# A change to a kernel

A Trainium2 kernel in Tile. Each change is traced through the code before it is run; then its result is given, and at the end why.

## The inputs

From the reference program:

~~~python
D_MODEL = 1024
BATCH = 1
SEQ = 2048
DEPTH = 1
GRID_W = 64
CTX_LEN = 256
NA_HEADS = 8
NA_HEAD_DIM = 64
NA_WIDTH = NA_HEADS * NA_HEAD_DIM
NA_WIN_ROWS = 8
NA_WIN_COLS = 16
RW_HEADS = 8
RW_HEAD_DIM = 64
RW_WIDTH = RW_HEADS * RW_HEAD_DIM
MIX_WIDTH = NA_WIDTH + RW_WIDTH
DECAY_LORA = 64
AAA_LORA = 64
GATE_LORA = 128
RW_PROJ = 3 * RW_WIDTH + 2 * DECAY_LORA + AAA_LORA + GATE_LORA
IN_PROJ = 3 * NA_WIDTH + RW_PROJ
D_FF = -(-8 * D_MODEL // (3 * 256)) * 256
NORM_EPS = 1e-6
RW_GN_EPS = 64e-5
kernel_name = 'hybrid_na_rwkv7_prefix_dit_layer'
_first_inputs = setup_inputs
~~~

The reference program's inputs, by name, type and shape:

~~~text
x: float32 [1, 2048, 1024]
c: float32 [1, 1024]
ctx: float32 [1, 256, 1024]
c_ctx: float32 [1024]
norm1_g: float32 [1, 1024]
norm2_g: float32 [1, 1024]
w_ada: float32 [1, 1024, 6144]
b_ada: float32 [1, 6144]
w_in: float32 [1, 1024, 3392]
na_q_g: float32 [1, 64]
na_k_g: float32 [1, 64]
na_rpb: float32 [1, 8, 15, 31]
rw_mu_prev: float32 [1, 1856]
rw_mu_next: float32 [1, 1856]
rw_w0: float32 [1, 2, 512]
rw_w_up: float32 [1, 2, 64, 512]
rw_a0: float32 [1, 2, 512]
rw_a_up: float32 [1, 2, 64, 512]
rw_g_up: float32 [1, 128, 512]
rw_k_k: float32 [1, 512]
rw_k_a: float32 [1, 512]
rw_r_k: float32 [1, 8, 64]
rw_ln_g: float32 [1, 512]
rw_ln_b: float32 [1, 512]
w_out: float32 [1, 1024, 1024]
ffn_w_in: float32 [1, 1024, 5632]
ffn_w_out: float32 [1, 2816, 1024]
~~~

## The kernel

This version passes the check below. Parts that the changes do not touch are left out, as marked.

~~~python
import math
import math
from contextlib import ExitStack
import numpy as np
import concourse.bass as bass
import concourse.tile as tile
from concourse import mybir
from concourse.masks import make_identity
F32 = mybir.dt.float32
F32R = mybir.dt.float32r
AF = mybir.ActivationFunctionType
ALU = mybir.AluOpType
AX = mybir.AxisListType
PSUM = bass.MemoryType.PSUM
DRAM = bass.MemoryType.DRAM
P = 128
T = 2048
L = 256
# ... lines 19 to 22 left out
HD = 64
# ... lines 24 to 34 left out
def setup(k, ctx, tc, I):
    nc = tc.nc
    k.tc, k.nc, k.I = tc, nc, I
    k.const = ctx.enter_context(tc.tile_pool(name="const", bufs=1))
# ... lines 39 to 41 left out
    k.ident = k.const.tile([P, P], F32, name="ident")
# ... lines 43 to 61 left out
def phase1(k):
    tc, nc, I = k.tc, k.nc, k.I
    with ExitStack() as ctx:
# ... lines 65 to 70 left out
        pt = ctx.enter_context(tc.tile_pool(name="pt", bufs=2, space=PSUM))
# ... lines 72 to 85 left out
        def load_u(b):
            t0, n = blocks[b]
            src = I["x"] if b < 4 else I["ctx"]
# ... lines 89 to 102 left out
        def make_u(b):
            n = blocks[b][1]
            st = 0 if b < 4 else 1
            for kk in range(KD):
# ... lines 107 to 110 left out
                nc.scalar.activation(uf[:, :n], tp[:, :n], AF.Identity, scale=s1[:, st, kk:kk + 1],
                                     bias=b1[:, st, kk:kk + 1])
# ... lines 113 to 116 left out
        for kk in range(KD):
# ... lines 118 to 173 left out
        class CM:
# ... lines 175 to 178 left out
            def block(s, b):
# ... lines 180 to 188 left out
                if s.prev:
                    pb, po, pacc = s.prev
# ... lines 191 to 247 left out
        nc.vector.tensor_scalar(nkk, vcol(k, "kk", 0, 4), -1.0, None, op0=ALU.mult)
# ... lines 249 to 363 left out
        builds = Jobs(load_build, work_build, 1)
        pmod = pm.tile([P, 512], F32, tag="pmod", name="pmod")
        ada_acc = []
        def load_ada(g, kk):
            wt = k.wp.tile([P, 512], F32, tag="w", name="wada2")
            nc.sync.dma_start(out=wt, in_=I["w_ada"][kk * P:(kk + 1) * P, 2048 + g * 512:2560 + g * 512])
# ... lines 370 to 383 left out
        def load_group(c0):
            ws = []
            for i in range(0, KD, 2):
                raw = k.rw.tile([P, 2, 256], F32, tag="raw", name="rawt")
                nc.sync.dma_start(out=raw, in_=w_in[i * P:(i + 2) * P, c0:c0 + 256].rearrange("(k p) c -> p k c", p=P))
                for j in range(2):
                    w = k.wp.tile([P, 2, 256], F32R, tag="w", name="wt")
                    nc.scalar.activation(w[:, 0, :], raw[:, j, :], AF.Copy)
# ... lines 392 to 394 left out
        def group(c0, ws, bs, post, beside=lambda: None):
            for b in bs:
                for j in range(0, blocks[b][1] // P, 2):
# ... lines 398 to 406 left out
                    post(acc, tok0(b) + j * P, c0 % 512)
                    beside()
        def store_grid(dst, pattern, rows, **sizes):
            v = dst[L:TT] if dst.shape[0] == TT else dst
            v = v.rearrange(pattern, **sizes)
            def f(t, c, o):
                for e in range(2):
                    if t < L:
                        nc.sync.dma_start(out=dst[t + e * P:t + (e + 1) * P, c:c + 256], in_=o[:, 256 * e:256 * e + 256])
                        continue
                    r = (t - L) // 64 + 2 * e
                    for i in range(2):
                        nc.sync.dma_start(out=v[(r + i) // rows, (r + i) % rows][..., c:c + 256],
                                          in_=o[64 * i:64 * i + 64, 256 * e:256 * e + 256])
            return f
        def post_copy(store):
            def f(acc, t, c):
                o = k.t2.tile([P, 512], F32, tag="t2", name="cp")
                nc.scalar.activation(o, acc, AF.Copy)
                store(t, c, o)
            return f
        def post_norm(store):
            def f(acc, t, c):
# ... lines 430 to 432 left out
                nc.vector.tensor_reduce(ss, o.rearrange("p (h d) -> p h d", h=8), axis=AX.X, op=ALU.add)
                nc.vector.tensor_scalar(ss, ss, 1.0 / HD, 1e-6, op0=ALU.mult, op1=ALU.add)
                nc.gpsimd.tensor_tensor(ss, ss, mhalf[:, 0:8], op=ALU.pow)
                nc.vector.tensor_tensor(o.rearrange("p (h d) -> p h d", h=8), acc.rearrange("p (h d) -> p h d", h=8),
                                        ss[:, :, None].to_broadcast([P, 8, HD]), op=ALU.mult)
# ... lines 438 to 446 left out
        def ctx_group(c0, post):
            ws = load_group(c0)
            return lambda: group(c0, ws, [4], post)
# ... lines 450 to 467 left out
        def beside():
            count[0] += 1
            if count[0] % 2:
                builds.run(1)
# ... lines 472 to 492 left out
        for hp, (c0, post) in enumerate(((512, p_k), (768, p_k), (1024, p_v), (0, p_q))):
            tile_(key(hp))
            tile_(rec(hp))
            group(c0, load_group(c0), [0, 1, 2, 3], post, beside)
            tile_(val(hp))
        group(256, load_group(256), [0, 1, 2, 3], p_q, beside)
        tile_(CM(*CG))
        run_deferred(True)
        while builds.todo or builds.ready:
            builds.run(1)
        run_deferred(True)
        nc.vector.tensor_tensor(k.modc, pmod[:, 0:32], vcol(k, "bada", 16, 32), op=ALU.add)
        for i_, o in ((0, 0), (1, 24)):
            tp = pt.tile([P, 512], F32, tag="tp", name="gtp")
            nc.tensor.transpose(tp[0:8, 0:P], k.modc[:, o:o + 8], k.ident)
            g8 = sp.tile([8, P], F32, tag="g8", name="g8", bufs=1)
            nc.vector.tensor_copy(g8, tp[0:8, 0:P])
            nc.sync.dma_start(out=k.d_gate[i_:i_ + 1, :].rearrange("o (k p) -> (o k) p", p=P), in_=g8)
# ... lines 511 to 526 stand in the diff
            new = lambda n: ctx.enter_context(k.tc.tile_pool(name=n, bufs=1))
            new("gap1").tile([P, GAP[0]], F32, name="gap1")
            s.ab = new("ab2")
            new("gap2").tile([P, GAP[1]], F32, name="gap2")
            s.at = new("at2")
            yield from s.stages()
# ... lines 533 to 577 stand in the diff
            transposes(kr, z[0], 2)
            yield "run", ("ACT", -0.3)
            nc.scalar.activation(kc, z[0][:, 0:L], AF.Copy)
# ... lines 581 to 587 stand in the diff
                n1, n2 = 2 * S.nk, 2 * S.nk + 4
                sg = at.tile([P, 12, P], F32, tag="sg", name="sg")
                nc.sync.dma_start(out=sg[:, 0:n1], in_=k.d_k[L + 256 * S.g0:L + 256 * (S.g0 + S.nk), cs].rearrange(
                    "(j p) n -> p j n", p=P))
                nc.sync.dma_start(out=sg[:, n1:n2],
# ... lines 593 to 601 stand in the diff
                    yield "run", ("PE", 0.44)
                    transposes(sg[:, i:n1], z[0], min(4, n1 - i))
                    yield "run", ("ACT", -0.52)
                    nc.scalar.activation(S.ks[:, i * P:min(i + 4, n1) * P], z[0][:, 0:min(4, n1 - i) * P], AF.Copy)
                    yield "put", z[0]
                z = []
# ... lines 608 to 676 stand in the diff
        for n in range(64):
            m, b = divmod(n, 4)
            yield "wait", ("operands", m)
            S, at = s.stage[m], s.ab
            nk = S.nk
# ... lines 682 to 705 stand in the diff
NU = 17
SHIFT = 1
NS = 18
def setup2(k):
# ... lines 710 to 716 stand in the diff
    banks = [(0.0, b) for b in banks]
    live = [[0.0, i, g, next(g), 0.0] for i, g in enumerate(streams)]
    while live:
        best, moved = None, False
        for e in list(live):
            while e[3] is not None and e[3][0] != "run":
                op, *args = e[3]
                if op == "post":
                    when[args[0]] = e[0]
                elif op == "put":
                    banks.extend((max(e[0], e[4]), b) for b in args)
                elif op == "get" and len(banks) >= args[1]:
                    banks.sort(key=lambda b: b[0])
                    for t, b in banks[:args[1]]:
                        e[0] = max(e[0], t)
                        args[0].append(b)
                    del banks[:args[1]]
                elif op == "wait" and all(v in when for v in args):
                    e[0] = max([e[0]] + [when[v] for v in args])
                else:
                    break
                e[3] = next(e[2], None)
                moved = True
            if e[3] is None:
                live.remove(e)
            elif e[3][0] == "run":
                key = (max(e[0], free.get(e[3][1][0], 0.0)), e[0] + LATE[e[1]], e[1])
                if best is None or key < best[0]:
                    best = (key, e)
        if best is None:
            assert moved or not live, [e[3] for e in live]
            continue
        e = best[1]
        t0 = e[0]
        for eng, us in e[3][1:]:
            t = max(t0, free.get(eng, 0.0)) if eng != "DMA" else t0
            if eng != "DMA":
                free[eng] = t + abs(us)
            e[4] = t + abs(us) + HOP
            if us > 0:
                e[0] = max(e[0], t + us + HOP)
        e[3] = next(e[2], None)
def phase2(k):
    tc, nc, I = k.tc, k.nc, k.I
    with ExitStack() as ctx:
# ... lines 762 to 768 left out
        ps = [ctx.enter_context(tc.tile_pool(name=f"ps{i}", bufs=1, space=PSUM)) for i in range(8)]
        banks = [ps[4 + i].tile([P, 512], F32, name=f"bank{i}") for i in range(2)]
        pch = [ps[6 + g].tile([P, 2, 4, 64], F32, name=f"pch{g}") for g in range(2)]
        H = (slice(0, 64), slice(64, 128))
# ... lines 773 to 776 left out
        for hf in range(2):
            for dd in range(2):
                for h in range(2):
                    isk = hf != h
                    for m, v in ((0, maskI[H[hf], h, dd]), (1, maskS[H[hf], dd])):
                        if m and not isk:
                            continue
                        base, row, col = 0, -1, 1
                        if dd and isk:
                            base, row = base - 63, 1
                        if dd and not m:
                            base, col = base + 63, -1
                        nc.gpsimd.affine_select(out=v, in_=v, compare_op=ALU.is_gt if m else ALU.is_ge, fill=0.0,
                                                base=base, pattern=[[col, 64]], channel_multiplier=row)
# ... lines 791 to 799 left out
        def builds(w):
            for s in range(NS):
                for hp in (w, w + 2):
                    yield from build(s, hp, w)
        def build(s, hp, w):
            G, j0 = s // 2, 4 * (s % 2)
            u = units[(4 * s + hp + SHIFT) % NU]
            if G > 1:
                yield "wait", ("chain", 2 * G - 3, 0), ("chain", 2 * G - 3, 1)
            if 4 * s + hp >= NU:
                yield "wait", ("chain", (4 * s + hp - NU) // 4, (4 * s + hp - NU) % 4 // 2)
# ... lines 811 to 814 left out
            src = k.d_b[hp, s]
            for h in range(2):
                if s > 1:
                    nc.sync.dma_start(out=u.ga[H[h], h:3:2 - h], in_=src[H[h], 0:512].rearrange(
                        "p (x j t) -> p x j t", x=2, j=4))
                else:
                    nc.sync.dma_start(out=u.ga[H[h], h], in_=src[H[h], 0:256].rearrange("p (j t) -> p j t", j=4))
            bk = bp.tile([P, 4, 128], F32, tag=f"bk{w}", name="bk", bufs=2)
            nc.sync.dma_start(out=bk, in_=src[:, 512:1024].rearrange("p (j t) -> p j t", j=4))
            yield "run", ("DMA", 3.0)
            N = 128 if s > 1 else 64
            for h in range(2):
                z = []
                yield "get", z, 1
                yield "run", ("PE", 1.0)
                gp = z[0].rearrange("p (j t) -> p j t", j=4)
                for j in range(4):
                    nc.tensor.matmul(gp[:, j, 0:N], bk[H[h], j], u.ga[H[h], h:3:2 - h, j, :] if s > 1 else
                                     u.ga[H[h], h, j, :], start=True, stop=True)
                yield "run", ("ACT", -0.43), ("DVE", -0.34)
                ko = H[1 - h]
                for i in range(2):
                    p0 = slice(64 * h + 32 * i, 64 * h + 32 * i + 32)
                    nc.scalar.activation(lx[p0, hp, j0:j0 + 4, 0:64 - 32 * i], gp[p0, :, 32 * i:64], AF.Copy)
                dc = "p (d c) t -> p d c t"
                nc.vector.tensor_tensor(u.ga[ko, h].rearrange(dc, d=2), gp[ko, :, 0:64].rearrange(dc, d=2),
                                        maskS[ko, :, None, :].to_broadcast([64, 2, 2, 64]), op=ALU.mult)
                if s > 1:
                    yield "run", ("DVE", -0.34)
                    nc.vector.tensor_tensor(u.gb[:, h].rearrange(dc, d=2), gp[:, :, 64:128].rearrange(dc, d=2),
                                            maskI[:, h, :, None, :].to_broadcast([P, 2, 2, 64]), op=ALU.mult)
                yield "put", z[0]
            yield "post", ("built", s, hp)
        def lates(g):
            for m in range(2 * NS):
                s, c = divmod(m, 2)
                if m > 1:
                    yield "wait", ("chunk", m - 2, g)
                bk = bl.tile([P, 2, 2, P], F32, tag="bkl", name="bkl")
                for q in range(2):
                    nc.sync.dma_start(out=bk[:, q], in_=k.d_b[2 * g + q, s, :, 512:1024].rearrange(
                        "p (d c x) -> c p d x", d=2, c=2)[c])
                yield "run", ("DMA", 3.0)
                z = []
                yield "get", z, 1
                yield "run", ("PE", 0.45)
                for q in range(2):
                    for dd in range(2):
                        nc.tensor.transpose(z[0][:, (2 * q + dd) * P:(2 * q + dd + 1) * P], bk[:, q, dd], k.ident)
                tt = TT_[m, g] = tp.tile([P, 2, 2, P], F32, tag=f"tt{g}", name="tt", bufs=2)
                yield "run", ("ACT", -0.52)
                nc.scalar.activation(tt.rearrange("p q d x -> p (q d x)"), z[0], AF.Copy)
                yield "put", z[0]
                yield "post", ("late", m, g)
        def inverses():
            for s in range(NS // 2):
                yield ("wait",) + tuple(("built", 2 * s + e, hp) for e in range(2) for hp in range(4))
# ... lines 872 to 892 left out
                for q in range(4, 32, 4):
                    m, n = q, 32 - q
                    yield "run", ("DVE", 0.2 + 9 * m * n / 960)
                    tv = tmp[:, :4 * m * n].rearrange("p (a b c) -> p a b c", a=m, c=4)
                    rv = red[:, :m * n].rearrange("p (a b) -> p a b", a=m)
                    nc.vector.tensor_tensor(tv, x[:, 0:m, None, q:q + 4].to_broadcast([P, m, n, 4]),
                                            x[:, q:q + 4, q:32].rearrange("p c b -> p b c")[:, None].to_broadcast(
                                                [P, m, n, 4]), op=ALU.mult)
                    nc.vector.tensor_reduce(rv, tv, axis=AX.X, op=ALU.add)
                    nc.vector.tensor_tensor(x[:, 0:m, q:32], x[:, 0:m, q:32], rv, op=ALU.add)
                yield "run", ("DVE", 2.4)
# ... lines 904 to 908 left out
                for h in range(2):
                    p0 = slice(64 * h + 32, 64 * h + 64)
                    for i in range(2):
                        nc.scalar.activation(lx[p0, 2 * i:2 * i + 2, :, 32:64], lx[p0, 2 * i:2 * i + 2, :, 0:32], AF.Copy)
                    nc.gpsimd.memset(lx[p0, :, :, 0:32], 0.0)
                fs = cp.tile([P, 32, 32], F32, tag="lu", name="fs")
                for i in range(2):
# ... lines 916 to 918 left out
                    yield "run", ("PE", 0.7)
# ... lines 920 to 927 left out
                    yield "run", ("PE", 1.0)
# ... lines 929 to 936 left out
                    yield "post", ("inv", s, 2 * i)
                    yield "post", ("inv", s, 2 * i + 1)
        def load_v(m):
            s, c = divmod(m, 2)
            zv = ZV[m] = ch.tile([P, 2, 2, 256], F32, tag="zv", name="zv", bufs=2)
            for h in range(2):
                for dd in range(2):
                    t0 = toks(s)[dd] + 64 * (1 - c if dd else c)
                    nc.sync.dma_start(out=zv[H[1 - h], h, dd, :], in_=k.d_vs[t0:t0 + 64, 256 * h:256 * h + 256])
        def store_y(m):
            s, c = divmod(m, 2)
            zv = ZV.pop(m)
            for h in range(2):
                for dd in range(2):
                    t0 = toks(s)[dd] + 64 * (1 - c if dd else c) - L
                    nc.sync.dma_start(out=k.d_y[dd][t0:t0 + 64, 256 * h:256 * h + 256], in_=zv[H[h], h, dd, :])
        def chains(g):
            z = ch.tile([P, 2, 2, 64], F32, tag=f"z{g}", name="z0", bufs=2)
            nc.gpsimd.memset(z, 0.0)
            if g:
                load_v(0)
                yield "post", ("values", 0)
            yield "run", ("DMA", 2.2)
            for s in range(NS):
                yield "wait", ("inv", s // 2, 2 * g + 1)
                us = [U.pop((s, 2 * g + q)) for q in range(2)]
                for c in range(2):
                    m = 2 * s + c
                    yield "wait", ("values", m), ("late", m, g)
                    if g and m + 1 < 2 * NS:
                        load_v(m + 1)
                        yield "post", ("values", m + 1)
                    z = yield from chain(s, c, g, z, us)
                    yield "post", ("chunk", m, g)
                yield "post", ("chain", s, g)
        dq = [(dd, q) for dd in range(2) for q in range(2)]
        kept = []
        def chain(s, c, g, z, us):
            lx, j0 = LX[s // 2], 4 * (s % 2)
            zv = ZV[2 * s + c]
            tt = TT_.pop((2 * s + c, g))
            rp, up_ = pch[g][:, 0], pch[g][:, 1]
            gs = slice(P * g, P * g + P)
            def slot(h, dd, q):
                return zv[:, h, dd, P * g + 64 * q:P * g + 64 * q + 64]
            def keep():
                for h, copy in ((0, nc.scalar.copy), (1, nc.vector.tensor_copy)):
                    copy(zv[H[h], h, :, gs], up_[H[h]].rearrange("p (d q) n -> p d (q n)", d=2))
            yield "run", ("ACT", 0.27), ("DVE", 0.2)
            nc.scalar.activation(zv[H[0], 0, :, gs], z[H[0]].rearrange("p d q n -> p d (q n)"), AF.Copy)
            nc.vector.tensor_copy(zv[H[1], 1, :, gs], z[H[1]].rearrange("p d q n -> p d (q n)"))
            yield "run", ("PE", 0.57)
            for i, (dd, q) in enumerate(dq):
                for h in range(2):
                    nc.tensor.matmul(rp[H[h], i, :], us[q].ga[:, h, 2 * dd + c, :], slot(h, dd, q),
# ... lines 992 to 994 left out
            nc.scalar.activation(rs, rp, AF.Copy)
            yield "run", ("PE", 0.57)
            for i, (dd, q) in enumerate(dq):
                for h in range(2):
                    nc.tensor.matmul(up_[H[h], i, :], lx[H[h], 2 * g + q, j0 + 2 * dd + c, :], rs[H[h], i, :],
                                     start=True, stop=True)
            yield "run", ("ACT", 0.27), ("DVE", 0.33)
            keep()
            yield "run", ("PE", 0.57)
            for i, (dd, q) in enumerate(dq):
                for h in range(2):
                    nc.tensor.matmul(rp[H[h], i, :], tt[:, q, dd, H[h]], slot(h, dd, q),
                                     start=True, stop=True)
            yield "run", ("DVE", 0.34)
# ... lines 1009 to 1011 left out
            if s > 1:
                yield "run", ("PE", -1.15)
                for i, (dd, q) in enumerate(dq):
                    for h in range(2):
                        nc.tensor.matmul(up_[H[h], i, :], us[q].ga[H[h], 2, 2 * dd + c, :], z[H[h], dd, q, :],
                                         start=True, stop=False)
                    for h in range(2):
                        nc.tensor.matmul(up_[H[h], i, :], us[q].gb[:, h, 2 * dd + c, :], slot(h, dd, q),
                                         start=False, stop=True)
            yield "run", ("DVE", 0.34)
            nc.vector.tensor_tensor(z2v, z2v, k.pc[:, s, g, c, :, None].to_broadcast([P, 4, 64]), op=ALU.mult)
            if s > 1:
                yield "run", ("ACT", -0.54)
                for h in range(2):
                    nc.scalar.copy(zv[H[h], h, :, gs], up_[H[h]].rearrange("p (d q) n -> p d (q n)", d=2))
                kept.append(2 * s + c)
                if kept.count(2 * s + c) == 2:
                    store_y(2 * s + c)
            return z2
        at = Attention(k, ps[:4])
        prepare = at.prepare()
        ahead = next(prepare)
# ... lines 1034 to 1041 stand in the diff
class TimeMixOutput:
    def __init__(s, k, ctx):
        tc, nc, I = k.tc, k.nc, k.I
        s.k = k
        cp = ctx.enter_context(tc.tile_pool(name="cp3", bufs=1))
        s.ld = ctx.enter_context(tc.tile_pool(name="ld3", bufs=2))
        s.pg = ctx.enter_context(tc.tile_pool(name="pg3", bufs=1, space=PSUM))
        s.gup, s.lng, s.lnb = (cp.tile([P, 512], F32, name=n) for n in ("gup", "lng", "lnb"))
        for h in range(2):
            for t_, src in ((s.gup, I["g_up"]), (s.lng, I["rows"][0:1, :].to_broadcast([P, 512])),
                            (s.lnb, I["rows"][1:2, :].to_broadcast([P, 512]))):
                nc.sync.dma_start(out=t_[:, 256 * h:256 * h + 256].rearrange("p (g n) -> p g n", n=HD),
                                  in_=src.rearrange("p (g h n) -> p h g n", h=2, n=HD)[:, h])
    def tile(s, y, j):
        k, nc = s.k, s.k.nc
        heads = lambda t_: t_.rearrange("p (h n) -> p h n", h=8)
        t = j * P
        y1 = s.ld.tile([P, 512], F32, tag="y1", name="y1")
        v = s.ld.tile([P, 512], F32, tag="v", name="v")
        gd = s.ld.tile([P, P], F32, tag="gd", name="gd")
        nc.sync.dma_start(out=y, in_=k.d_y[0][t:t + P, :])
        nc.sync.dma_start(out=y1, in_=k.d_y[1][t:t + P, :])
        nc.sync.dma_start(out=v, in_=k.d_vs[L + t:L + t + P, :])
        nc.sync.dma_start(out=gd, in_=k.d_gd[:, t:t + P])
        g = s.pg.tile([P, 512], F32, tag="g", name="g")
        nc.tensor.matmul(g, gd, s.gup, start=True, stop=True)
        nc.gpsimd.tensor_tensor(y, y, y1, op=ALU.add)
        mu = s.ld.tile([P, 8], F32, tag="mu", name="mu")
        nc.vector.tensor_reduce(mu, heads(y), axis=AX.X, op=ALU.add)
        nc.vector.tensor_scalar(mu, mu, -1.0 / HD, None, op0=ALU.mult)
        nc.vector.tensor_tensor(heads(y), heads(y), mu[:, :, None].to_broadcast([P, 8, HD]), op=ALU.add)
        nc.scalar.activation(y1, y, AF.Square)
        va = s.ld.tile([P, 8], F32, tag="va", name="va")
        nc.vector.tensor_reduce(va, heads(y1), axis=AX.X, op=ALU.add)
        nc.vector.tensor_scalar(va, va, 1.0 / HD, 64e-5, op0=ALU.mult, op1=ALU.add)
        nc.gpsimd.tensor_tensor(va, va, k.mhalf[:, 0:8], op=ALU.pow)
        nc.vector.tensor_tensor(heads(y), heads(y), va[:, :, None].to_broadcast([P, 8, HD]), op=ALU.mult)
        nc.gpsimd.tensor_tensor(heads(v), heads(v), k.bon[:, j, :, None].to_broadcast([P, 8, HD]), op=ALU.mult)
        nc.gpsimd.tensor_tensor(v, v, s.lnb, op=ALU.add)
        nc.vector.tensor_tensor(y, y, s.lng, op=ALU.mult)
        nc.vector.tensor_tensor(y, y, v, op=ALU.add)
        nc.vector.tensor_tensor(y, y, g, op=ALU.mult)
def phase4(k):
    tc, nc, I = k.tc, k.nc, k.I
    out = I["out"]
    with ExitStack() as ctx:
# ... lines 1088 to 1090 left out
        pt = ctx.enter_context(tc.tile_pool(name="pt5", bufs=2, space=PSUM))
        dr = ctx.enter_context(tc.tile_pool(name="dr5", bufs=1, space=DRAM))
        def gate(pool, i):
            g = pool.tile([P, D], F32, name=f"gate{i}")
            nc.sync.dma_start(out=g, in_=k.d_gate[i:i + 1, :].to_broadcast([P, D]))
# ... lines 1096 to 1099 left out
        d_h1 = dr.tile([T, D], F32, name="d_h1")
        d_u = dr.tile([16, 2, P, 4, P], F32, name="d_u")
        rs = cp.tile([P, 16], F32, name="rs2")
        w_out = I["w_out"]
        sub, add = ALU.subtract, ALU.add
        def split(hl, v, eng):
            nc.scalar.activation(hl[0], v, AF.Copy)
# ... lines 1107 to 1115 left out
        def make_u(u, b, i, tile2):
            j0, nt = BLOCKS[b]
            c = slice(i * P, i * P + P)
# ... lines 1119 to 1138 left out
        def load_w1(p, g):
            raw = []
            c0 = g * DFF + p * 256
            for hf in range(2):
                r = w1r.tile([P, 4, 256], F32, tag="raw1", name="raw1")
                nc.sync.dma_start(out=r, in_=I["w1"][512 * hf:512 * hf + 512, c0:c0 + 256].rearrange(
# ... lines 1145 to 1148 left out
        with ExitStack() as c2:
# ... lines 1150 to 1157 left out
            for kk in range(KD):
                w = wp[KD - 1 - kk].tile([P, 2, D], F32R, name=f"wo{kk}")
                raw = w1r.tile([P, D], F32, tag="raw1", name="raw")
                if kk < 4:
                    nc.sync.dma_start(out=raw, in_=w_out[kk * P:(kk + 1) * P, :])
                else:
                    for i in range(2):
                        r0 = 512 + 256 * (kk % 2) + 128 * i + 64 * ((kk - 4) // 2)
                        nc.sync.dma_start(out=raw[64 * i:64 * i + 64, :], in_=w_out[r0:r0 + 64, :])
# ... lines 1167 to 1175 left out
            def prepared(mx):
                mh = ml_.tile([P, KD, P], F32R, tag="mh", name="mh")
                ml = ml_.tile([P, KD, P], F32R, tag="ml", name="ml")
                for hf in range(2):
                    tp = pt.tile([P, 4, P], F32, tag="tp", name="mtp")
                    for i in range(4):
                        kk = 4 * hf + i
                        nc.tensor.transpose(tp[:, i, :], mx[:, kk * P:(kk + 1) * P], k.ident)
# ... lines 1184 to 1186 left out
            def norm2(xn, j):
                for hf in range(2):
# ... lines 1189 to 1193 left out
                    for i in range(4):
                        kk = 4 * hf + i
                        nc.scalar.activation(uf[:, i, :], tp[:, i, :], AF.Identity, scale=s2[:, kk:kk + 1],
                                             bias=b2[:, kk:kk + 1])
# ... lines 1198 to 1239 left out
        with ExitStack() as c2:
# ... lines 1241 to 1251 left out
            def combinations(raw):
# ... lines 1253 to 1255 left out
                for i in range(7):
# ... lines 1257 to 1262 left out
                    hl = [w1p.tile([P, 4, P], F32R, tag="w1", name="w1") for _ in range(2)]
                    split(hl, (a11, a12, s[1], s[0], a21, a12, a22)[i], nc.vector if i in (1, 4, 6) else nc.gpsimd)
                    yield hl
            def whole(u, p, g, use):
                raw = first.pop(0) if first else load_w1(p, g)
                for f in range(2):
                    acc = bank()
                    q = 0
                    for hf in range(2):
                        hl = [w1p.tile([P, 4, P], F32R, tag="w1", name="w1") for _ in range(2)]
# ... lines 1273 to 1280 left out
            def hidden(u, n, p, g, use):
                raw = first.pop(0) if first else load_w1(p, g)
# ... lines 1283 to 1285 left out
                for i, w in enumerate(combinations(raw)):
# ... lines 1287 to 1293 left out
                    if i == 0:
                        c = t_()
                        nc.scalar.activation(c, acc, AF.Copy)
# ... lines 1297 to 1316 left out
            for bi, (j0, nt) in enumerate(BLOCKS):
# ... lines 1318 to 1320 left out
                for pi, np_ in enumerate(PARTS):
                    fh, fl = (fp.tile([P, 4, 768], F32R, tag=t_, name=t_) for t_ in ("fh", "fl"))
                    end = pi == len(PARTS) - 1
                    for q in range(np_):
                        silu = {}
                        def gated(f, t, v):
                            th = silu[f, t] = tp2.tile([P, 384], F32, tag="t", name="th")[:, 0:n]
                            nc.scalar.activation(th, v, AF.Tanh, scale=0.5)
                            nc.vector.scalar_tensor_tensor(th, th, 1.0, v, op0=add, op1=ALU.mult)
                        def raised(f, t, v):
                            th, o = silu[f, t], slice(n * t, n * t + n)
# ... lines 1332 to 1347 left out
                    for m in range(2):
                        o = slice(m * 512, (m + 1) * 512)
                        w2 = []
                        for f in range(2 * np_):
# ... lines 1352 to 1354 left out
                            nc.sync.dma_start(out=raw, in_=I["w2"][r0:r0 + P, o])
# ... lines 1356 to 1358 left out
                        for j in range(nt):
                            acc = bank()
                            ts = slice(j * P, (j + 1) * P)
# ... lines 1362 to 1374 left out
def pack(i):
    f = np.float32
    l0 = {n: (v if n in ("x", "c", "ctx", "c_ctx") else np.asarray(v)[0]) for n, v in i.items()}
    l0 = {n: np.ascontiguousarray(v) for n, v in l0.items()}
    def cols(v):
        v = np.asarray(v).reshape(-1)
        n = -(-v.size // 128)
        o = np.zeros(n * 128, v.dtype)
        o[:v.size] = v
        return o.reshape(n, 128).T
    def mu(v):
        return np.concatenate([cols(v[0:512]), cols(v[512:1024]), cols(v[1536:1664]), cols(v[1664:1728]),
                               cols(v[1728:1856]), cols(v[1024:1536])], 1)
    rk = np.zeros((128, 4, 2), l0["rw_r_k"].dtype)
    for h in range(8):
        rk[(h % 2) * 64:(h % 2) * 64 + 64, h // 2, h % 2] = l0["rw_r_k"][h]
    dup = lambda v: np.concatenate([v, v])[:, None]
    pvec = np.concatenate([cols(l0["norm1_g"]), cols(l0["norm2_g"]), cols(l0["b_ada"]), cols(l0["c"]),
                           cols(l0["c_ctx"]), mu(l0["rw_mu_prev"]), mu(l0["rw_mu_next"]), cols(l0["rw_w0"]),
                           cols(l0["rw_a0"]), cols(l0["rw_k_k"]), cols(l0["rw_k_a"]), rk.reshape(128, 8),
                           dup(l0["na_q_g"]), dup(l0["na_k_g"])], 1)
# ... lines 1396 to 1427 stand in the diff
        setup(k, ctx, tc, I)
        setup2(k)
        phase1(k)
        with tc.tile_pool(name="mid", bufs=1) as k.mid:
            phase2(k)
            phase4(k)
def kernel(**inputs):
    import concourse.bacc as bacc
    from concourse.bass_utils import run_bass_kernel_spmd
    arrays = pack({n: np.asarray(v) for n, v in inputs.items()})
    nc = bacc.Bacc("TRN2", target_bir_lowering=False, num_devices=1)
    feeds, aps = {}, {}
    for n, a in arrays.items():
        a = np.ascontiguousarray(a)
        feeds[f"in_{n}_dram"] = a
        aps[n] = nc.dram_tensor(f"in_{n}_dram", a.shape, mybir.dt.from_np(a.dtype), kind="ExternalInput").ap()
    aps["out"] = nc.dram_tensor("out_0_dram", (T, D), F32, kind="ExternalOutput").ap()
    with tile.TileContext(nc, schedule_with_timeline_sim=True) as tc:
        tile_layer(tc, aps)
    r = run_bass_kernel_spmd(nc, [feeds], core_ids=[0])
    return r.results[0]["out_0_dram"].reshape(1, T, D)
~~~

## The check

Each version is built for the chip and then run in the instruction-level simulator with its race detector on. The run must end, and the outputs must be finite and agree with the reference within bounds. A version can fail by a data race, a semaphore race, a deadlock, NaN or inf, wrong values, a read of memory that it has not written, or a refusal by the build. The simulator fills memory that was never written with NaN and refuses most reads of bytes that still belong to an earlier tile. Tile gives a tile its slot at its first write; tiles of one tag take their slots in the order in which the code first writes them, while other ready work may be reordered; a deadlock over slots is found when the kernel is built. The race detector takes semaphore waits and drains, with what follows from them, as order. Queue order serves between TensorE's matmuls and transposes, except in the row-tile case below; on another engine it does not order a compute instruction's write after an earlier compute instruction's read, whatever the distance. It also counts as data races, when nothing orders them, two engines on one PSUM bank and 32-partition quadrant, reads included; two matmuls from different row tiles of one tiling mode into one bank and quadrant; and two Pool instructions in which different Q7 cores both read or both write the same 16 partitions, the cores being counted from each operand's start partition. A wait on an engine's compute instruction covers its earlier compute instructions. Most reads of SBUF or PSUM bytes last written under another tensor's name are refused, padding included.

## Change 1, to the kernel above

~~~diff
--- before.py
+++ after.py
@@ -511,16 +511,15 @@
         group(1280, load_group(1280), [0, 1, 2, 3], p_v)
 KR0, NR, KC0 = (0, 4, 12, 20), (12, 16, 16, 12), (0, 8, 24, 32)
 RT, CT = (0, 1, 1, 2), (0, 1, 1, 2)
-RR0, RC0 = (4, 0, 0), (16, 8, 0)
 GAP = 154, 510
 class Attention:
     def __init__(s, k, psum):
         s.k = k
         s.stage, s.probs = {}, {}
         s.sw = [psum[h].tile([P, 512], F32, name=f"sw{h}") for h in range(2)]
-        sx, po = (psum[2 + i].tile([P, 512], F32, name=n) for i, n in enumerate(("sx", "po")))
-        s.sx = [sx[:, L * h:L * h + L] for h in range(2)]
-        s.po = [po[:, P * i:P * i + P] for i in range(4)]
+        sx = [psum[2 + h].tile([P, 512], F32, name=f"sx{h}") for h in range(2)]
+        s.sx = [v[:, 0:L] for v in sx]
+        s.po = [v[:, L + P * i:L + P * i + P] for v in sx for i in range(2)]
     def prepare(s):
         k, nc, I = s.k, s.k.nc, s.k.I
         with ExitStack() as ctx:
@@ -533,45 +532,21 @@
             yield "wait", ("outputs",)
     def stages(s):
         k, at, nc, I = s.k, s.at, s.k.nc, s.k.I
-        H = slice(0, 64), slice(64, 128)
         gs = at.tile([P, 1], F32, name="gs")
         nc.vector.scalar_tensor_tensor(gs, vcol(k, "qg"), HD ** -0.5, vcol(k, "kg"), op0=ALU.mult, op1=ALU.mult)
-        s.mk = at.tile([P, 2048], F32R, name="mk")
-        for o in (0, 1024):
-            am = at.tile([P, 1024], F32, tag="sg", name="am")
-            nc.sync.dma_start(out=am, in_=I["amask"][:, o:o + 1024])
-            nc.vector.tensor_copy(s.mk[:, o:o + 1024], am)
-        qz = [[at.tile([P, 512], F32, name=f"qz{i}{h}") for h in range(2)] for i in range(2)]
-        for i in range(2):
-            for h in range(2):
-                nc.gpsimd.memset(qz[i][h][H[1 - h]], 0.0)
         def transposes(src, tp, n):
             for j in range(n):
                 nc.tensor.transpose(tp[:, j * P:(j + 1) * P], src[:, j, :], k.ident)
         for hp in range(4):
             cs = slice(hp * P, (hp + 1) * P)
-            if hp:
-                yield "wait", ("stage", 4 * hp - 2, 0), ("stage", 4 * hp - 2, 1)
-            er = at.tile([P, 2, 48, 16], F32, tag="sg", name="er")
-            for h in range(2):
-                base = I["rpb"][2 * hp + h:2 * hp + h + 1]
-                for dr in range(8):
-                    src = bass.AP(base.tensor, base.offset + 24 + 1 + dr, [[24, 16], [24, 48], [1, 16]])
-                    nc.sync.dma_start(out=er[16 * dr:16 * dr + 16, h], in_=src)
-            if hp:
-                yield "wait", ("stage", 4 * hp - 1, 0), ("stage", 4 * hp - 1, 1), ("products", 16 * hp - 1)
-            yield "run", ("DMA", 3.0)
-            es = at.tile([P, 2, 4, 48, 4], F32, tag="es", name="es")
-            for h in range(2):
-                yield "run", ("Pool", 1.9)
-                for g in range(4):
-                    nc.gpsimd.tensor_copy(es[:, h, g], er[:, h, ::-1, ::-1][:, :, 4 * g:4 * g + 4])
-            vc = at.tile([P, 2, P], F32, tag="vc", name="vc")
+            if hp > 1:
+                yield "wait", ("stage", 4 * hp - 5), ("products", 16 * hp - 17)
+            vc = at.tile([P, 2, P], F32, tag="vc", name="vc", bufs=2)
             nc.sync.dma_start(out=vc, in_=k.d_v[0:L, cs].rearrange("(j p) n -> p j n", p=P))
             kr = at.tile([P, 2, P], F32, tag="sg", name="kr")
             nc.sync.dma_start(out=kr, in_=k.d_k[0:L, cs].rearrange("(j p) n -> p j n", p=P))
             yield "run", ("DMA", 3.0)
-            kc = at.tile([P, L], F32, tag="kc", name="kc")
+            kc = at.tile([P, L], F32, tag="kc", name="kc", bufs=2)
             z = []
             yield "get", z, 1
             yield "run", ("PE", 0.22)
@@ -581,7 +556,7 @@
             yield "put", z[0]
             for a in range(4):
                 S = K()
-                S.a, S.cs, S.es, S.vc, S.kc = a, cs, es, vc, kc
+                S.a, S.hp, S.cs, S.vc, S.kc = a, hp, cs, vc, kc
                 m = 4 * hp + a
                 S.nk = NR[a] // 4
                 S.g0 = KR0[a] // 4
@@ -593,9 +568,9 @@
                                   in_=k.d_q[512 * a:512 * a + 512, cs].rearrange("(b p) n -> p b n", p=P))
                 yield "run", ("DMA", 3.0)
                 if m > 1:
-                    yield "wait", ("stage", m - 2, 0), ("stage", m - 2, 1)
+                    yield "wait", ("stage", m - 2)
                 S.ks = at.tile([P, 1024], F32, tag="ks", name="ks", bufs=2)
-                S.qz = qz[m % 2]
+                S.q = at.tile([P, 512], F32, tag="q", name="q", bufs=2)
                 for i in range(0, n1, 4):
                     z = []
                     yield "get", z, 1
@@ -608,69 +583,84 @@
                 yield "get", z, 1
                 yield "run", ("PE", 0.44)
                 transposes(sg[:, n1:n2], z[0], 4)
-                yield "run", ("DVE", -1.2)
-                for h in range(2):
-                    nc.vector.tensor_scalar(S.qz[h][H[h]], z[0][H[h]], gs[H[h]], None, op0=ALU.mult)
+                yield "run", ("DVE", -0.7)
+                nc.vector.tensor_scalar(S.q, z[0], gs, None, op0=ALU.mult)
                 yield "put", z[0]
                 s.stage[m] = S
                 yield "post", ("operands", m)
-    def head(s, h):
+    def tiles(s):
         k, nc = s.k, s.k.nc
-        sw, sx = s.sw[h], s.sx[h]
-        def window(S, b):
+        sw, sx = s.sw, s.sx
+        H = slice(0, 64), slice(64, 128)
+        def scores(S, b):
             W = 128 * S.nk
-            yield "run", ("PE", -0.0021 * W)
+            yield "run", ("PE", -0.0018 * (W + 256))
             kk = S.ks.rearrange("p (g c) -> p g c", c=256)[:, 0:S.nk, 4 * KC0[b]:4 * KC0[b] + P]
-            nc.tensor.matmul(sw[:, 0:W].rearrange("p (g c) -> p g c", c=P), S.qz[h][:, b * P:(b + 1) * P], kk,
-                             start=True, stop=False)
-            n = 3 * RT[S.a] + CT[b]
-            nc.tensor.matmul(sw[:, 0:W], s.mk[:, n % 4 * P:n % 4 * P + P], s.mk[:, 512 + n // 4 * 512:][:, 0:W],
-                             start=False, stop=True)
-        def context(S, b):
-            yield "run", ("PE", -0.43)
-            nc.tensor.matmul(sx, S.qz[h][:, b * P:(b + 1) * P], S.kc, start=True, stop=True)
+            for h, win in ((0, 1), (1, 1), (0, 0), (1, 0)):
+                q = S.q[H[h], b * P:(b + 1) * P]
+                if win:
+                    nc.tensor.matmul(sw[h][:, 0:W].rearrange("p (g c) -> p g c", c=P), q, kk[H[h]], start=True, stop=True)
+                else:
+                    nc.tensor.matmul(sx[h], q, S.kc[H[h]], start=True, stop=True)
+        kinds = [(hp, a, c) for hp in range(4) for a in range(4) for c in range(3)]
+        bias = {}
+        def load_bias():
+            if kinds:
+                hp, a, c = i = kinds.pop(0)
+                W = 32 * NR[a]
+                bias[i] = s.at.tile([P, 2, 512], F32, tag="es", name="es", bufs=3)
+                nc.sync.dma_start(out=bias[i][:, :, 0:W], in_=k.I["rpb"][hp, RT[a], c][:, :, 0:W])
         for m in range(16):
             yield "wait", ("operands", m)
+            if not m:
+                load_bias()
+                load_bias()
             S, at = s.stage[m], s.ab
-            r, nk = RT[S.a], S.nk
+            nk = S.nk
             W = 128 * nk
-            yield from window(S, 0)
-            yield from context(S, 0)
+            yield from scores(S, 0)
             for b in range(4):
                 n = 4 * m + b
+                if b != 2:
+                    load_bias()
+                es = bias[S.hp, S.a, CT[b]]
                 if n > 1:
                     yield "wait", ("products", n - 2)
-                st = at.tile([P, 6], F32, tag=f"st{h}", name="st", bufs=3)
-                pr = at.tile([P, 6, P], F32, tag="pr", name="pr", bufs=4)
-                pT, pr = pr, pr.rearrange("p j c -> p (j c)")
-                c = RC0[CT[b]]
-                yield "run", ("DVE", 0.6 + W / 960)
-                nc.vector.tensor_reduce(st[:, 1:2], sx, axis=AX.X, op=ALU.max)
-                e = S.es[:, h, RR0[r] // 4:RR0[r] // 4 + nk, c:c + 32, :].rearrange("p g c r -> p g (c r)")
-                nc.vector.tensor_tensor_reduce(out=pr[:, 0:W].rearrange("p (g c) -> p g c", c=P),
-                                               in0=sw[:, 0:W].rearrange("p (g c) -> p g c", c=P), in1=e, scale=1.0,
-                                               scalar=-3.0e38, op0=ALU.add, op1=ALU.max, accum_out=st[:, 0:1])
-                nc.vector.tensor_scalar(st[:, 2:3], st[:, 0:1], st[:, 1:2], -1.0, op0=ALU.max, op1=ALU.mult)
-                yield "run", ("ACT", 0.58 + 0.00083 * W)
-                nc.scalar.activation(pr[:, 512:768], sx, AF.Exp, bias=st[:, 2:3], accum_out=st[:, 3:4])
-                nc.scalar.activation(pr[:, 0:W], pr[:, 0:W], AF.Exp, bias=st[:, 2:3], accum_out=st[:, 4:5])
-                yield "run", ("PE", 0.11 * (nk + 2))
-                for j in range(2):
-                    nc.tensor.transpose(sx[:, j * P:(j + 1) * P], pr[:, 512 + j * P:512 + (j + 1) * P], k.ident)
-                for j in range(nk):
-                    nc.tensor.transpose(sw[:, j * P:(j + 1) * P], pr[:, j * P:(j + 1) * P], k.ident)
-                yield "run", ("ACT", 0.4 + 0.00083 * W)
-                nc.scalar.activation(pT[:, 4:6, :].rearrange("p a b -> p (a b)"), sx, AF.Copy)
-                nc.scalar.activation(pT[:, 0:nk, :].rearrange("p a b -> p (a b)"), sw[:, 0:W], AF.Copy)
+                st = at.tile([P, 6, 2], F32, tag="st", name="st", bufs=3)
+                pr = at.tile([P, 2, 6, P], F32, tag="pr", name="pr", bufs=2)
+                p_ = [pr[:, h].rearrange("p j c -> p (j c)") for h in range(2)]
+                for h in range(2):
+                    yield "run", ("DVE", -0.6 - W / 960)
+                    nc.vector.tensor_reduce(st[:, 1, h:h + 1], sx[h], axis=AX.X, op=ALU.max)
+                    nc.vector.tensor_tensor_reduce(out=p_[h][:, 0:W], in0=sw[h][:, 0:W], in1=es[:, h, 0:W], scale=1.0,
+                                                   scalar=-3.0e38, op0=ALU.add, op1=ALU.max, accum_out=st[:, 0, h:h + 1])
+                    nc.vector.tensor_scalar(st[:, 2, h:h + 1], st[:, 0, h:h + 1], st[:, 1, h:h + 1], -1.0, op0=ALU.max,
+                                            op1=ALU.mult)
+                for h in range(2):
+                    yield "run", ("ACT", 0.58 + 0.00083 * W)
+                    nc.scalar.activation(p_[h][:, 512:768], sx[h], AF.Exp, bias=st[:, 2, h:h + 1],
+                                         accum_out=st[:, 3, h:h + 1])
+                    nc.scalar.activation(p_[h][:, 0:W], p_[h][:, 0:W], AF.Exp, bias=st[:, 2, h:h + 1],
+                                         accum_out=st[:, 4, h:h + 1])
+                yield "run", ("PE", 0.22 * (nk + 2))
+                for h in range(2):
+                    for j in range(2):
+                        nc.tensor.transpose(sx[h][:, j * P:(j + 1) * P], pr[:, h, 4 + j], k.ident)
+                for h in range(2):
+                    for j in range(nk):
+                        nc.tensor.transpose(sw[h][:, j * P:(j + 1) * P], pr[:, h, j], k.ident)
+                yield "run", ("ACT", 0.8 + 0.0017 * W)
+                for h in range(2):
+                    nc.scalar.activation(p_[h][:, 512:768], sx[h], AF.Copy)
+                    nc.scalar.activation(p_[h][:, 0:W], sw[h][:, 0:W], AF.Copy)
                 if b < 3:
-                    yield from window(S, b + 1)
-                    yield from context(S, b + 1)
+                    yield from scores(S, b + 1)
                 yield "run", ("DVE", -0.25)
-                nc.vector.tensor_tensor(st[:, 5:6], st[:, 3:4], st[:, 4:5], op=ALU.add)
-                nc.vector.reciprocal(st[:, 5:6], st[:, 5:6])
-                s.probs[n, h] = pT, st
-                yield "post", ("probs", n, h)
-            yield "post", ("stage", m, h)
+                nc.vector.tensor_tensor(st[:, 5], st[:, 3], st[:, 4], op=ALU.add)
+                nc.vector.reciprocal(st[:, 5], st[:, 5])
+                s.probs[n] = pr, st
+                yield "post", ("probs", n)
+            yield "post", ("stage", m)
     def products(s):
         k, nc = s.k, s.k.nc
         H = slice(0, 64), slice(64, 128)
@@ -682,24 +672,24 @@
             vw = at.tile([P, 4, P], F32, tag="vw", name="vw", bufs=2)
             nc.sync.dma_start(out=vw[:, 0:nk, :], in_=k.d_v[L:TT, S.cs].rearrange("(g p) n -> p g n", p=256)
                               [4 * KC0[b]:4 * KC0[b] + P, S.g0:S.g0 + nk])
-            yield "wait", ("probs", n, 0), ("probs", n, 1)
-            pT, st = zip(*(s.probs.pop((n, h)) for h in range(2)))
+            yield "wait", ("probs", n)
+            pT, st = s.probs.pop(n)
             po, pt = s.po[n % 2], s.po[2 + n % 2]
             yield "run", ("PE", 0.215 * (2 + nk))
             for j in range(2 + nk):
                 for h in range(2):
                     v = S.vc[:, j, H[h]] if j < 2 else vw[:, j - 2, H[h]]
-                    nc.tensor.matmul(po[H[h]], v, pT[h][:, (j + 4) % 6, :], start=j == 0, stop=j == nk + 1)
+                    nc.tensor.matmul(po[H[h]], v, pT[:, h, (j + 4) % 6, :], start=j == 0, stop=j == nk + 1)
             yield "post", ("products", n)
             yield "run", ("ACT", 0.2)
             oT = at.tile([P, P], F32, tag="oT", name="oT", bufs=2)
             nc.scalar.activation(oT, po, AF.Copy)
             yield "run", ("PE", 0.11)
             nc.tensor.transpose(pt, oT, k.ident)
-            yield "run", ("DVE", -0.4)
+            yield "run", ("DVE", -0.25)
             ot = at.tile([P, P], F32, tag="ot", name="ot", bufs=2)
-            for h in range(2):
-                nc.vector.tensor_scalar(ot[:, H[h]], pt[:, H[h]], st[h][:, 5:6], None, op0=ALU.mult)
+            nc.vector.tensor_tensor(ot.rearrange("p (h n) -> p h n", h=2), pt.rearrange("p (h n) -> p h n", h=2),
+                                    st[:, 5, :, None].to_broadcast([P, 2, HD]), op=ALU.mult)
             dst = k.d_mix[:, S.cs].rearrange("(a r b c) n -> a b r c n", a=4, r=8, b=4)[S.a, b]
             nc.sync.dma_start(out=dst, in_=ot)
         yield "post", ("outputs",)
@@ -710,7 +700,7 @@
     d = k.dram
     k.d_y = [d.tile([T, 512], F32, name=f"d_y{i}") for i in range(2)]
     k.d_mix = d.tile([T, 512], F32, name="d_mix")
-LATE = (60, 60, 60, -10, -10, 0, 0, 0, 60, 60, 0)
+LATE = (60, 60, 60, -10, -10, 0, 0, 0, 60, 0)
 HOP = 0.3
 def emit(banks, *streams):
     free, when = {}, {}
@@ -1034,8 +1024,8 @@
         def prepare_all():
             yield ahead
             yield from prepare
-        emit(banks, chains(0), inverses(), chains(1), lates(0), lates(1), builds(0), builds(1), at.products(), at.head(0),
-             at.head(1), prepare_all())
+        emit(banks, chains(0), inverses(), chains(1), lates(0), lates(1), builds(0), builds(1), at.products(), at.tiles(),
+             prepare_all())
 ORDER = 7, 8, 6, 9, 5, 10, 4, 11, 3, 12, 2, 13, 1, 14, 0, 15
 BLOCKS = (0, 4), (4, 6), (10, 6)
 PARTS = (1, 2, 2, 2, 2, 2)
@@ -1396,32 +1386,24 @@
     rows = np.stack([l0["rw_ln_g"], l0["rw_ln_b"]])
     return {"x": l0["x"][0], "ctx": l0["ctx"][0], "pvec": np.ascontiguousarray(pvec), "rows": rows,
             "w_ada": l0["w_ada"], "w_in": l0["w_in"], "w_up": l0["rw_w_up"], "a_up": l0["rw_a_up"],
-            "g_up": l0["rw_g_up"], "rpb": pad_rpb(l0["na_rpb"]), "amask": attention_masks(), "w_out": l0["w_out"], "w1": l0["ffn_w_in"],
+            "g_up": l0["rw_g_up"], "rpb": attention_bias(l0["na_rpb"]),
+            "w_out": l0["w_out"], "w1": l0["ffn_w_in"],
             "w2": l0["ffn_w_out"]}
-def attention_masks():
-    q = np.arange(128)
-    out = np.zeros((4, 32, 4 * 128 + 3 * 512), np.float32)
-    for i in range(4):
-        out[i, 0:8, 128 * i:128 * i + 128] = np.arange(8)[:, None] == q // 16
-        out[i, 8:24, 128 * i:128 * i + 128] = np.arange(16)[:, None] == q % 16
-    for r, a in enumerate((0, 1, 3)):
-        n = (12, 16, 16, 12)[a]
-        s = np.clip(8 * a + np.arange(8) - 4, 0, 24)[:, None]
-        kr = (0, 4, 12, 20)[a] + np.arange(n)
-        rows = ((kr < s) | (kr >= s + 8)).reshape(8, n // 4, 1, 4)
-        for c, b in enumerate((0, 1, 3)):
-            s = np.clip(16 * b + np.arange(16) - 8, 0, 48)[:, None]
-            kc = (0, 8, 24, 32)[b] + np.arange(32)
-            cols = ((kc < s) | (kc >= s + 16)).reshape(16, 1, 32, 1)
-            i, o = (3 * r + c) % 4, 512 + (3 * r + c) // 4 * 512
-            for x, y in ((slice(0, 8), rows), (slice(8, 24), cols)):
-                v = np.broadcast_to(y, (y.shape[0], n // 4, 32, 4)).reshape(y.shape[0], 32 * n)
-                out[i, x, o:o + 32 * n] = v * np.float32(-1e30)
-    return out.reshape(128, -1)
-def pad_rpb(r):
-    o = np.zeros((8, 24, 64), r.dtype)
-    o[:, 4:19, 16:47] = r
-    return np.ascontiguousarray(o[:, ::-1, ::-1].transpose(0, 2, 1))
+def attention_bias(r):
+    o = np.zeros((4, 3, 3, P, 2, 512), np.float32)
+    qr, qc = (v[:, None, None, None] for v in np.divmod(np.arange(P), 16))
+    for i, a in enumerate((0, 1, 3)):
+        n = NR[a]
+        for j, b in enumerate((0, 1, 3)):
+            y, x = 8 * a + qr, 16 * b + qc
+            g, c, e = np.ogrid[0:n // 4, 0:32, 0:4]
+            ky, kx = KR0[a] + 4 * g + e, KC0[b] + c
+            sy, sx = np.clip(y - 4, 0, 24), np.clip(x - 8, 0, 48)
+            near = (ky >= sy) & (ky < sy + 8) & (kx >= sx) & (kx < sx + 16)
+            v = r[:, np.where(near, ky - y + 7, 0), np.where(near, kx - x + 15, 0)]
+            v = np.where(near, v, np.float32(-1e30)).reshape(4, 2, P, 32 * n)
+            o[:, i, j, :, :, 0:32 * n] = v.transpose(0, 2, 1, 3)
+    return o
 def tile_layer(tc, I):
     with ExitStack() as ctx:
         k = K()
~~~

### Trace

1. Hunks in order.
- `RR0, RC0` removed.
- `__init__`: `sx` becomes two PSUM tiles, `psum[2]` and `psum[3]`. `s.sx[h]` is columns 0:256 of each. `po[0], po[1]` are columns 256:384 and 384:512 of `sx0`; `po[2], po[3]` are the same columns of `sx1`.
- `stages`: `mk`, `qz`, `er` and the old `es` go; `vc` and `kc` get bufs=2; the waits change.
- `S.hp` added; `S.q` is tag "q", bufs=2, written by one `tensor_scalar`.
- `head(h)` becomes `tiles`: 64-row matmuls for both heads, bias by DMA (tag "es", bufs=3), `st` [P,6,2], `pr` [P,2,6,P] bufs=2.
- `products`: key `("probs", n)`, new indexing, one `tensor_tensor`.
- `LATE` and `emit`: ten streams.
- `pack`: `attention_bias` replaces the masks and the padded table.

2. Row tiles in `scores`. The operands `S.q[H[h], ...]`, `kk[H[h]]` and `S.kc[H[h]]` have 64 rows. Head 0 is the row tile at partition 0 and head 1 the row tile at partition 64. The four matmuls write `sw0` (row 0), `sw1` (row 64), `sx0[0:256]` (row 0) and `sx1[0:256]` (row 64), all on 128 partitions. Do two row tiles meet in one bank? The Trainium skill, "PSUM — Partial Sum Buffer", states that different row tiles may not access one bank at once. Here `psum[h]` and `psum[2 + h]` give each head its own banks. The other TensorE writers of `sx0` and `sx1` are the transposes, with 128 rows, and `matmul(po[H[h]], v, pT[:, h, ...])`, also 128 rows with 64 columns. These use other tiling modes, so queue order serves. No pair of row tiles of one mode shares a bank.

3. Shared banks between engines. ScalarE reads `po` (`activation(oT, po, AF.Copy)`) in `sx0` while TensorE may write `sx[0]`. VectorE reads `pt` in `sx1` while ScalarE reads `sx[1]`. All are views of one tile per bank, `sx = [psum[2 + h].tile(...)]`, and Tile orders same-bank pairs of two engines within a tensor. The conflict closes on that line.

4. Accumulation bits. The `po` group in `sx0` runs `start=j == 0` to `stop=j == nk + 1`. The same skill page states that a first matmul clears the bits of the whole bank on the quadrants it writes. Could a score matmul or transpose into `sx0` fall inside the group? The loop over `j, h` has no `yield`, so its 2·(2+nk) matmuls are traced together. Each writes the tile `sx0`. Whether Tile keeps TensorE writes to disjoint columns of one bank in trace order is not printed. If a `sx[0]` write were moved inside the group, the sum would be overwritten. This is a possible fault and is not shown. Within the group, h=0 uses quadrants 0-1 and h=1 quadrants 2-3, so the two starts are independent. In the other direction, clearing harms no `sx` data, since every `sx` write is `start=True, stop=True` or a transpose.

5. Bias ring. `kinds` has 48 entries, K0..K47, with K(3m+c) serving stage m. At m=0 K0 and K1 are loaded. b=0 loads K2 and reads K0. b=1 loads K3 and reads K1. b=2 loads nothing and reads K1. b=3 loads K4 and reads K2. With three slots K3 needs K0's slot, whose last read was at b=0. K4 needs K1's, last read at b=2. At m=1, b=0 loads K5 into K2's slot and reads K3. At m=15, b=0 loads K47; later calls find `kinds` empty, and b=3 reads K47. Every slot's readers are traced before the load that reuses it. The DMA writes `[:, :, 0:W]` with W = 32·NR[a], and the read is `es[:, h, 0:W]` with W = 128·(NR[a]//4): 384 or 512 both ways. Nothing unwritten is read.

6. Bias values. Query partition p has row p//16 and column p%16, which agrees with `dst` "(a r b c)". Key order is (g, c, e) with ky = KR0+4g+e and kx = KC0+c, matching `4 * KC0[b]` over `c=256`. Kind RT=1 is built for a=1 and also serves a=2: KR0−8a is −4 in both, and the clip is inactive for y in 8..23. Column kind 1 is built for b=1 and serves b=2: KC0−16b is −8 in both. Inside `near`, ky−y+7 lies in 0..14 and kx−x+15 in 0..30 (x=0, kx=15 gives 30). `reshape(4, 2, P, 32*n)` makes head 2hp+h, and the transpose gives [hp, P, h, W]. Coverage at a=3: rows 20..31 hold windows sy 20..24. Every query has near keys, so the maximum is finite.

7. `pr` and `st`. Exp writes `p_[h][512:768]` and `[0:W]`; the transposes read blocks 4, 5 and 0..nk−1. `products` reads `(j+4)%6`: 4, 5, 0..nk−1, and for nk=3 block 3 is never touched. `pr` n needs the slot of n−2, and `wait ("products", n-2)` precedes it, posted after the last `pT` read. `st` n needs the slot of n−3, whose last read is the final `tensor_tensor` of product n−3, traced before product n−2's matmuls. Rows 0..5 of `st` are written for both heads before `st[:, 5]` is formed. The final multiply has one PSUM input, `pt`, and a broadcast [P,2,64].

8. Stage rings. `vc`/`kc` for hp need the slots of hp−2. For hp=2 the waits are stage 3 and product 15, the last readers of hp=0; for hp=3 stage 7 and product 31. `S.q` and `S.ks` at m follow `wait ("stage", m-2)`. At hp=1 no wait stands: `kr` takes tag "sg" after stage 3's transposes, earlier in the same stream. The `sg` load of m precedes the stage wait but depends only on m−1's transposes. `emit` has ten streams and `LATE` ten entries; removed keys `("stage", m, h)` and `("probs", n, h)` have no printed waiter left.

9. Pool use. `load_bias` allocates from `s.at` after `("operands", 0)`, when the pool exists; it stays open until `("outputs",)`. Bytes per partition in `at2` before, the small `gs` aside: mk 8192, qz 8192, es 6144, sg 6144, vc 1024, kc 1024, ks 8192, total 38912. After, `gs` again aside: es 12288, q 4096, sg 6144, vc 2048, kc 2048, ks 8192, total 34816. `pr` was 4×3072 and is 2×6144, equal. Space shrinks. DMA loads of "es" now land at other offsets over freed phase-1 memory; the layout that `GAP` serves is not printed.

10. Weighing. No certain fault appears. The riskiest new access is the `po` group and its ScalarE read inside bank `sx0`, beside the score writes. It is closed by `s.po` being views of the tile `sx[h]`, and by the matmul loop that holds no `yield`. The remaining risk is a reordering as in step 4, or an unordered reuse as in step 9. The version is expected to pass.

Verdict before the run: it passes the check (chance of passing: 72 in 100).

### Result

The version passed the check.

## Why change 1 passed

A near version failed with a data race:

~~~text
PsumBankConflict: PSUM bank conflict (core 0): PE WRITE(sx_9783) and the earlier PE WRITE(sx_9783) both use PSUM bank 2, partitions 0-31, and nothing orders them: the earlier instruction is PE instruction #4895 and engine PE is only synchronized with PE instructions through #4887. PSUM collision: two Tensor Engine matmuls from different row tiles (stationary operands at SBUF partitions 64 and 0, tiling mode 64x128) write the same PSUM bank quadrant (partitions 0-127 and 0-127) without ordering. The PE array runs different row tiles of one tiling mode concurrently; on trn2 this is NRT error 1004 (PSUM_COLLISION) at 4 or more fp32 columns per matmul and silently wrong sums at 1-2 columns.
[cut]
~~~

From that version to this one (the hunks that bear on the fault; 3 others are left out):

~~~diff
--- before.py
+++ after.py
@@ -518,6 +518,7 @@
         s.stage, s.probs = {}, {}
         s.sw = [psum[h].tile([P, 512], F32, name=f"sw{h}") for h in range(2)]
-        s.sx, po = (psum[2 + i].tile([P, 512], F32, name=n) for i, n in enumerate(("sx", "po")))
-        s.po = [po[:, P * i:P * i + P] for i in range(4)]
+        sx = [psum[2 + h].tile([P, 512], F32, name=f"sx{h}") for h in range(2)]
+        s.sx = [v[:, 0:L] for v in sx]
+        s.po = [v[:, L + P * i:L + P * i + P] for v in sx for i in range(2)]
     def prepare(s):
         k, nc, I = s.k, s.k.nc, s.k.I
@@ -592,15 +593,14 @@
         sw, sx = s.sw, s.sx
         H = slice(0, 64), slice(64, 128)
-        sxh = [sx[:, L * h:L * h + L] for h in range(2)]
         def scores(S, b):
             W = 128 * S.nk
             yield "run", ("PE", -0.0018 * (W + 256))
             kk = S.ks.rearrange("p (g c) -> p g c", c=256)[:, 0:S.nk, 4 * KC0[b]:4 * KC0[b] + P]
-            for h, win in ((0, 1), (1, 0), (1, 1), (0, 0)):
+            for h, win in ((0, 1), (1, 1), (0, 0), (1, 0)):
                 q = S.q[H[h], b * P:(b + 1) * P]
                 if win:
                     nc.tensor.matmul(sw[h][:, 0:W].rearrange("p (g c) -> p g c", c=P), q, kk[H[h]], start=True, stop=True)
                 else:
-                    nc.tensor.matmul(sxh[h], q, S.kc[H[h]], start=True, stop=True)
+                    nc.tensor.matmul(sx[h], q, S.kc[H[h]], start=True, stop=True)
         kinds = [(hp, a, c) for hp in range(4) for a in range(4) for c in range(3)]
         bias = {}
~~~

The change drops the zero-padded `qz` and multiplies with 64-row operands: `q = S.q[H[h], b * P:(b + 1) * P]`. Head 0 and head 1 become different row tiles, starting at SBUF partitions 0 and 64, and both write all 128 output partitions. The deciding rule is in the Trainium skill, "PSUM — Partial Sum Buffer": different row tiles may not access one bank at the same time, and software must keep them apart. The message states the same rule.

The near version kept one tile `sx` from `psum[2]` and cut it by columns, `sxh = [sx[:, L * h:L * h + L] for h in range(2)]`. Its order `(0, 1), (1, 0), (1, 1), (0, 0)` writes `sxh[1]` and then `sxh[0]`, likely the pair named: two PE writes of `sx_9783` in bank 2, "stationary operands at SBUF partitions 64 and 0, tiling mode 64x128". Disjoint columns and the `sw[1]` matmul between them gave no order.

The passing version has `sx = [psum[2 + h].tile([P, 512], F32, name=f"sx{h}") for h in range(2)]`, so each bank takes score matmuls from one row tile only, as `sw[h]` already did. The kernel before the change shared one `sx` bank safely because `qz` spanned all 128 partitions. The chip was not run.

The trace in hindsight. Step 2 decided it: it named the two row tiles and closed the bank question on `psum[h]` and `psum[2 + h]`. Two details were wrong, and the verdict rested on neither. Step 7 said that rows 0..5 of `st` are written before `st[:, 5]` is formed, but only rows 0..4 are, since row 5 is that sum and its reciprocal. Step 8 said that the `sg` load of m depends only on m−1's transposes, but at a=0 the earlier tile of tag "sg" is `kr`, so it depends on `kr`'s transposes. Step 10 ranked the `po` group in `sx0` as riskiest, while the near version's fault lay at the place of step 2. Step 2's "queue order serves" for other tiling modes rests on the check's rule; the chip was not run. Step 3 rested on Tile ordering engines within one tile. Steps 4 and 9 left doubts on unprinted ordering and the `GAP` layout; the pass settles both for this build in the simulator only.

To carry over. When a change turns 128-row matmuls into 64-row ones starting at partitions 0 and 64, list the PSUM tile that each writes. Two row tiles of one tiling mode writing one bank and quadrant collide even on disjoint columns when nothing orders them, so check that each has its own bank or quadrant, or a wait or an explicit drain between them.
